# A change to a kernel

A Trainium2 kernel in raw Bass. Each change is traced through the code before it is run; then its result is given, and at the end why.

## The inputs

From the reference program:

~~~python
D_MODEL = 1024
BATCH = 1
SEQ = 1024
DEPTH = 2
DEC_BATCH = 1
DEC_SEQ = 64
PAST_LEN = 512
CHUNK = 64
WIDTH_A = 512
WIDTH_B = 512
MIX_WIDTH = WIDTH_A + WIDTH_B
SSM_GROUP_CH = 16
SSM_GROUPS = WIDTH_A // SSM_GROUP_CH
SSM_STATE = 64
POOL_WINDOWS = (2, 4, 8, 16)
POOL_GROUPS = len(POOL_WINDOWS)
POOL_GROUP_CH = WIDTH_B // POOL_GROUPS
POOL_HIST = max(POOL_WINDOWS) - 1
D_FF = 4 * D_MODEL
RMS_EPS = 1e-5
DT_MIN = 1e-3
DT_MAX = 1e-1
kernel_name = "s5_pool_hybrid_stream_step"
_drawn_inputs = setup_inputs
def setup_inputs(seed: int = 0) -> dict:
    key = jax.random.key(seed)
    ks = jax.random.split(key, 24)
    f32 = jnp.float32
    nrm = lambda k, s, sc: jax.random.normal(k, s, f32) * sc
    n_idx = jnp.arange(SSM_STATE, dtype=f32)
    lam_re = -0.5 + 0.01 * jax.random.normal(ks[5], (DEPTH, SSM_GROUPS, SSM_STATE), f32)
    lam_im = math.pi * n_idx[None, None, :] + 0.01 * jax.random.normal(ks[6], (DEPTH, SSM_GROUPS, SSM_STATE), f32)
    log_dt = jax.random.uniform(ks[7], (DEPTH, SSM_GROUPS), f32, math.log(DT_MIN), math.log(DT_MAX))
    return {
        "x_prompt": nrm(ks[0], (BATCH, SEQ, D_MODEL), 1.0),
        "x_sample": nrm(ks[1], (DEC_BATCH, DEC_SEQ, D_MODEL), 1.0),
        "state_ssm_re": nrm(ks[2], (DEPTH, DEC_BATCH, SSM_GROUPS, SSM_STATE), 0.1),
        "state_ssm_im": nrm(ks[3], (DEPTH, DEC_BATCH, SSM_GROUPS, SSM_STATE), 0.1),
        "state_pool": nrm(ks[4], (DEPTH, DEC_BATCH, POOL_HIST, WIDTH_B), 1.0),
        "g_mix": 1.0 + nrm(ks[8], (DEPTH, D_MODEL), 0.02),
        "g_ffn": 1.0 + nrm(ks[9], (DEPTH, D_MODEL), 0.02),
        "w_in": nrm(ks[10], (DEPTH, D_MODEL, MIX_WIDTH), D_MODEL ** -0.5),
        "ssm_lambda_re": lam_re,
        "ssm_lambda_im": lam_im,
        "ssm_log_dt": log_dt,
        "ssm_b_re": nrm(ks[11], (DEPTH, SSM_GROUPS, SSM_STATE, SSM_GROUP_CH), (2 * SSM_GROUP_CH) ** -0.5),
        "ssm_b_im": nrm(ks[12], (DEPTH, SSM_GROUPS, SSM_STATE, SSM_GROUP_CH), (2 * SSM_GROUP_CH) ** -0.5),
        "ssm_c_re": nrm(ks[13], (DEPTH, SSM_GROUPS, SSM_GROUP_CH, SSM_STATE), (2 * SSM_STATE) ** -0.5),
        "ssm_c_im": nrm(ks[14], (DEPTH, SSM_GROUPS, SSM_GROUP_CH, SSM_STATE), (2 * SSM_STATE) ** -0.5),
        "ssm_d": nrm(ks[15], (DEPTH, WIDTH_A), 1.0),
        "w_glu": nrm(ks[16], (DEPTH, WIDTH_A, WIDTH_A), WIDTH_A ** -0.5),
        "w_pool": nrm(ks[17], (DEPTH, POOL_GROUPS, POOL_GROUP_CH, POOL_GROUP_CH), POOL_GROUP_CH ** -0.5),
        "pool_scale": 1.0 + nrm(ks[18], (DEPTH, WIDTH_B), 0.05),
        "w_out": nrm(ks[19], (DEPTH, MIX_WIDTH, D_MODEL), MIX_WIDTH ** -0.5),
        "w_ff1": nrm(ks[20], (DEPTH, D_MODEL, D_FF), D_MODEL ** -0.5),
        "w_ff2": nrm(ks[21], (DEPTH, D_FF, D_MODEL), D_FF ** -0.5),
        "g_final": 1.0 + nrm(ks[22], (D_MODEL,), 0.02),
    }
def setup_inputs(seed=0):
    import zlib
    import numpy as np
    out = dict(_drawn_inputs(seed))
    spreads = {}
    factors = {'ssm_lambda_re': 3.14, 'ssm_c_re': 3.127, 'ssm_c_im': 3.169, 'g_final': 2.815}
    for name, (base, spread) in spreads.items():
        noise = np.random.default_rng([zlib.crc32(name.encode()), seed]).standard_normal(out[name].shape)
        drawn = base * np.exp(spread * noise) if base else spread * noise
        out[name] = __import__('jax').numpy.asarray(drawn.astype(out[name].dtype))
    for name, factor in factors.items():
        out[name] = (out[name] * factor).astype(out[name].dtype)
    return out
~~~

## The kernel

This version passes the check below. Parts that the changes do not touch are left out, as marked.

~~~python
from contextlib import ExitStack
import numpy as np
import concourse.bass as bass
from concourse import mybir
F32 = mybir.dt.float32
F32R = mybir.dt.float32r
ALU = mybir.AluOpType
ACT = mybir.ActivationFunctionType
P = 128
DM = 1024
LAYERS = 2
SEQ, DSEQ = 1024, 64
BLK = 8
JP, JS = SEQ // BLK, DSEQ // BLK
J = JP + JS
JW = J + 1
T = BLK * J
KD = DM // P
KA = 4
DFF = 4 * DM
GROUPS, CH, ST = 32, 16, 64
# ... lines 22 to 25 left out
B_WIN, B_WOB, B_GLU, B_WOA, B_FF = 0, 8, 12, 14, 18
FFC = DFF // P // KD
NB = B_FF
NSRC = B_FF + 2 * KD * FFC
NC = 2 * FFC
HT = T // 4
PT = 2 * HT
OPS = 14 + KD
# ... lines 34 to 40 stand in the diff
T_WIN, T_POOL, T_WOB, T_GLU, T_WOA, T_FF = 0, 8, 12, 20, 24, 32
NT = T_FF
# ... lines 43 to 51 left out
L_FFN, L_NEXT, L_SCALE, NLP = 0, 8, 16, 20
# ... lines 53 to 87 left out
def hybrid_trunk(nc, x_in, w_blocks, w_pool, prep_in, gain0, layer_in, dstate_in,
                 y_out, pool_out, ssm_out):
    x_hist = nc.dram_tensor("x_kept", (KD, P, T), F32, kind="Internal").ap()
# ... lines 91 to 97 left out
    with ExitStack() as ctx:
# ... lines 99 to 103 left out
        def sem(name):
            return ctx.enter_context(nc.semaphore(name))
# ... lines 106 to 116 left out
        H = KD * T
        hhi = at("h_high", H, [P, KD, T], F32R)
# ... lines 119 to 123 left out
        bhi = at("b_high", H, [P, 7, KA, HT], F32R)
        blo = at("b_low", H + 7 * KA * HT, [P, 7, KA, HT], F32R)
        F = H + 14 * KA * HT
        tf = at("t_sums", F, [P, 4, HT])
        u2 = at("u2", F, [P, HT])
        u3 = at("u3", F + HT, [P, HT])
        b1 = at("b1", F + 4 * HT, [P, PT])
        p1 = at("p1", F + 4 * HT, [P, HT])
        s1sum = at("s1", F + 6 * HT, [P, 512])
# ... lines 133 to 195 left out
        last_sq = at("last_squares", E, [P, 2, PT])
        A = R + 6144
        rms = at("rms", A, [P, T])
        late = at("dve_products_late", A, [P, 4, 4 * J])
        tr = at("work_r", A + 1088, [P, T])
        ts = at("work_s", A + 2176, [P, T])
        hr = at("hidden_r", A + 1088, [P, 2, PT])
        hsq = at("hidden_squares", A + 2176, [P, 2, PT])
        S = A + 3264
        ones = at("ones", S, [P, P])
        g0 = at("gain_0", S + 128, [P, KD])
        lp = at("layer_params", S + 136, [P, NLP])
        rmag = at("decay", S + 160, [P, GP])
# ... lines 209 to 215 stand in the diff
        wlo_made = sem("wlo_made")
        tile_done = sem("tile_done")
        tile_free = sem("tile_free")
# ... lines 219 to 224 left out
        sq_made = sem("sq_made")
        first_added = sem("first_added")
        sq_added = sem("sq_added")
        hhi_made = sem("hhi_made")
        h_made = sem("h_made")
        x_kept = sem("x_kept_s")
        rstd = sem("rstd")
        ones_set = sem("ones_set")
        dve = sem("dve_step")
# ... lines 234 to 276 left out
        b1_made = sem("b1_made")
        bhi_made = sem("bhi_made")
# ... lines 279 to 284 stand in the diff
        op_lo = sem("op_lo")
        op_done = sem("op_done")
        p1_kept = sem("p1_kept")
        u2_made = sem("u2_made")
        u3_made = sem("u3_made")
        u4_made = sem("u4_made")
        c11_made = sem("c11_made")
        c12_made = sem("c12_made")
        c21_made = sem("c21_made")
        c22_made = sem("c22_made")
        hr_made = sem("hr_made")
        hsq_made = sem("hsq_made")
        f2_free = sem("f2_free")
# ... lines 298 to 303 left out
        def f32(ap):
            return ap.bitcast(F32)
        def halves(tile, flat, also=()):
            yield (tile[:, 0:2, 0:WIDE], flat[:, 0:2 * WIDE].rearrange("p (c n) -> p c n", c=2),
                   *(a[:, 0:2 * WIDE].rearrange("p (c n) -> p c n", c=2) for a in also))
            yield (tile[:, 2, 0:2 * J], flat[:, 2 * WIDE:T], *(a[:, 2 * WIDE:T] for a in also))
        class Steps:
            def __init__(self, eng, semaphore):
                self.eng, self.sem, self.n = eng, semaphore, 0
            def __call__(self, ins):
                ins.then_inc(self.sem, 1)
                self.n += 1
            def wait(self):
                if self.n:
                    self.eng.wait_ge(self.sem, self.n)
        def operand(l, n):
            if l == LAYERS - 1 and n >= LOPS - 2:
# ... lines 321 to 327 left out
        def ff_landed(l, n):
            return 16 * (n // 4 + 1 + (l * (NB // 2 + FFB // 4) + NB // 2 if n % 4 < 2 else l * FFB // 4))
        def operand_source(n):
            i = n % OPS
            if i >= 14:
# ... lines 333 to 347 stand in the diff
        KERNELS = {9: 0, 11: 1, 12: 2, 14: 3}
        block = ctx.enter_context(nc.Block())
        @block.sync
        def _(sp):
            def fetch(b):
                l, n = divmod(b, NB)
                if b > 1:
                    sp.wait_ge(wlo_made, b - 1)
                if l and n < 2:
                    sp.wait_ge(op_lo, LOPS - 6 + 2 * n)
# ... lines 358 to 360 left out
            def fetch_ff(l, n):
# ... lines 362 to 370 left out
                first = l * NSRC + B_FF + 16 * (cc // 2)
# ... lines 372 to 404 left out
            for l in range(LAYERS):
                LB, LT = l * NB, l * NT
# ... lines 407 to 444 left out
        def _(pe):
# ... lines 446 to 498 left out
            def drives(l, q):
# ... lines 500 to 504 left out
                for g in range(4):
# ... lines 506 to 508 left out
                    for ri in range(2):
                        for gl in range(2):
                            mm = pe.matmul(out[ST * gl:ST * gl + ST, ri * J:(ri + 1) * J],
# ... lines 512 to 520 left out
            for l in range(LAYERS):
                LB, LT = l * NB, l * NT
                def first_tiles():
# ... lines 524 to 526 left out
                    for k in range(KD):
# ... lines 528 to 531 left out
                        mm = products(0, 0, k, k, hhi, hlo, k == 0, k == KD - 1)
                        if k == KD - 1:
                            mm.then_inc(tile_done, 1)
# ... lines 535 to 537 left out
                        if k:
                            products(1, 1, k - 1, k - 1, hhi, hlo, k == 1, False)
                    products(1, 1, KD - 1, KD - 1, hhi, hlo, False, True).then_inc(tile_done, 1)
                if l == 0:
                    first_tiles()
                for t in range(0 if l else 2, KD):
# ... lines 544 to 550 stand in the diff
                        if t == 1 and k == 1:
                            sum_part(2 * l, 0)
# ... lines 553 to 555 left out
                    product(t % 2, t % 2, 0, KD, hhi, hlo, ready)
# ... lines 557 to 566 left out
                for i in range(KA):
# ... lines 568 to 570 left out
                    for c, (a, b) in enumerate(CHUNKS):
                        out = ps[i % 2][:, c, 0:(b - a) * J].rearrange("p (t j) -> p t j", j=J)
                        pe.matmul(out[:, :, 0:JP], wp[:, k, :], ub[:, k, a:b, 2:2 + JP], start=True, stop=True)
                        mm = pe.matmul(out[:, :, JP:J], wp[:, k, :], ub[:, k, a:b, JP + 4:J + 4],
# ... lines 575 to 584 left out
                def carry(q):
# ... lines 586 to 592 left out
                    for u in range(4 * q, 4 * q + 4, 2):
# ... lines 594 to 599 left out
                        for i in range(2):
                            for ri in range(2):
                                for gl in range(2):
                                    rows = slice(ST * gl, ST * gl + ST)
                                    mm = pe.matmul(sm[gl][:, i * J:(i + 1) * J], cy[rows, u + i, ri, :],
# ... lines 605 to 633 left out
                for n in range(2):
                    tile_at(LT + T_GLU + n)
# ... lines 636 to 644 left out
                for n in range(KD):
                    half_tile(B_WOA, T_WOA, n, yah, yal, None if n else lambda k: pe.wait_ge(ya_made, l * KA + k + 1))
                pe.wait_ge(carry_free, l * GP + GP)
                L = l * LOPS
# ... lines 649 to 671 stand in the diff
                    wh, wl = operand(l, OPS * p + 14 + t)
# ... lines 673 to 679 stand in the diff
                    return mm
                for p in range(2 * NC):
# ... lines 682 to 693 left out
                    hid = KA * (2 * NC * l + p)
# ... lines 695 to 703 stand in the diff
                    pe.wait_ge(hid_made, hid + 3)
# ... lines 705 to 707 left out
                    for t in range(2):
# ... lines 709 to 715 stand in the diff
                        if l == 0 and t == 6 and p in KERNELS:
                            kernels(1, KERNELS[p])
            def last_products(i, ks):
                _, m, cols, out = last_tile(i)
                wh, wl = operand(1, LOPS - KD + m)
                for k in ks:
                    for n, (wt, xt) in enumerate(((wh, ghi), (wh, glo), (wl, ghi))):
                        mm = pe.matmul(out, wt[:, k * P:(k + 1) * P], xt[:, k, cols.start - PT:cols.stop - PT],
                                       start=(k == HID_ORDER[0] and n == 0), stop=(k == HID_ORDER[-1] and n == 2))
                return mm
            u = 4 * NC * LAYERS - 2
            hid = KA * (2 * NC * LAYERS - 1)
            pe.wait_ge(u4_made, u + 2)
            pe.wait_ge(c22_made, u + 2)
            pe.wait_ge(c21_made, u + 2)
            pe.wait_ge(c12_made, u + 1)
# ... lines 732 to 741 left out
            for i in range(4, 2 * KD):
                if i == 5:
                    pe.wait_ge(c12_made, u + 2)
                if i >= 6:
                    pe.wait_ge(last_free, i - 5)
                if i < KD:
                    pe.wait_ge(op_lo, LAYERS * LOPS - KD + i + 1)
# ... lines 749 to 753 left out
        def _(act):
            act.sem_inc(small_free, 2)
            def split_hi(b):
                act.wait_ge(raw_landed[b % 2], 16 * (b // NB * (NB // 2 + FFB // 4) + b % NB // 2 + 1))
                act.activation(w_parts(b)[0], raw[:, b % 2, :], ACT.Copy).then_inc(whi_made, 1)
            def ahead(b, last_tile):
                if b < LAYERS * NB:
# ... lines 761 to 774 stand in the diff
                    n = SM["sum", phase, c]
                    act.wait_ge(small_done, n + 1)
                    act.activation(rms[:, a * J:b * J], sm[n % 2][:, 0:(b - a) * J], ACT.Sqrt,
                                   scale=1.0 / DM, bias=eps_col[:, :]).then_inc(small_free, 1)
            def turns(l, q):
# ... lines 780 to 787 left out
                for ri in range(2):
                    n = SM["turn", l, q, ri]
                    act.wait_ge(small_done, n + 1)
                    act.activation(d.bt[:, :, ri, :], sm[n % 2][:, :].rearrange("p (g n) -> p g n", n=P),
                                   ACT.Copy).then_inc(small_free, 1)
# ... lines 793 to 858 left out
            for l in range(LAYERS):
                LB, LT = l * NB, l * NT
# ... lines 861 to 945 left out
                for m in range(KA):
                    act.wait_ge(tile_done, LT + T_GLU + m + 1)
                    for pt_, out in halves(ps[m % 2], (tr, ts)[m % 2][:, :]):
                        ins = act.activation(out, pt_, ACT.Sigmoid)
                    ins.then_inc(sig_made, 1)
                    if m % 2:
                        ahead(LB + B_GLU + m // 2 + 2, LT + T_GLU + m)
                    act.wait_ge(tile_free, LT + T_GLU + m + 1 + 2)
                    act.activation(yah[:, m, :], ya[:, m, :], ACT.Copy).then_inc(yah_made, 1)
                L = l * LOPS
                FT = 2 * NC * KD * l
                def high(n):
                    p, i = divmod(n, OPS)
                    if l == LAYERS - 1 and n >= LOPS - 2:
                        act.wait_ge(op_done, L + LOPS - KD)
                    elif n >= RING:
                        act.wait_ge(op_done, L + n - RING + 1)
                    else:
                        act.wait_ge(tile_done, LT + T_FF - (2 if n < 2 else 0))
                    if i < 14:
                        j, k = divmod(i, 7)
                        u = 2 * (2 * NC * l + p) + j
                        if k in (0, 3, 5):
# ... lines 969 to 995 stand in the diff
                    act.wait_ge(hr_made, n + 1)
                    if n > 1:
                        act.wait_ge(hid_made, n - 1)
# ... lines 999 to 1015 stand in the diff
                    high(n)
                for p in range(2 * NC):
# ... lines 1018 to 1028 stand in the diff
                                hidden_squares(u - 1, 1)
                                hidden_squares(u - 1, 0)
                        late_unit = p == 0 and j == 0
# ... lines 1032 to 1037 stand in the diff
                        if late_unit:
                            roots(2 * l + 1, (0, 1))
# ... lines 1040 to 1042 left out
                    if l and p == 2 * NC - 1:
                        high(LOPS - 2)
                        high(LOPS - 1)
                        break
                    if p == 0:
                        roots(2 * l + 1, (2,))
# ... lines 1049 to 1055 stand in the diff
                        if l == 0:
                            if p == ANGLES and t == 0:
# ... lines 1058 to 1060 left out
                            if p in DRIVES and t == 3:
                                turns(1, DRIVES[p])
# ... lines 1063 to 1073 stand in the diff
                            if t > 2:
                                act.wait_ge(sq_added, 21 + t - 2)
                            act.activation(last_sq[:, t % 2, :] if t else rms[:, 0:PT], x[:, t, 0:PT],
                                           ACT.Square).then_inc(sq_made, 1)
            for i in range(2 * KD):
                c, m, cols, _ = last_tile(i)
                act.wait_ge(last_free, i + 1)
                if m > 2:
                    act.wait_ge(sq_added, 28 + 7 * c + m - 2)
                act.activation(((tr, ts)[m % 2] if m else rms)[:, cols], x[:, m, cols], ACT.Square).then_inc(sq_made, 1)
# ... lines 1084 to 1091 left out
        def _(v):
# ... lines 1093 to 1104 left out
            def low_h(m, n, gain):
                v.wait_ge(hhi_made, n + 1)
                v.scalar_tensor_tensor(hlo[:, m, :], x[:, m, :], gain[:, m:m + 1], f32(hhi[:, m, :]),
                                       ALU.mult, ALU.subtract).then_inc(h_made, 1)
# ... lines 1109 to 1376 left out
            for l in range(LAYERS):
                LB, LT = l * NB, l * NT
                def win_a(t):
# ... lines 1380 to 1382 left out
                    for pt_, out, r in halves(ps[t % 2], (tr, ts)[t % 2][:, :], (rms[:, :],)):
                        ins = v.tensor_tensor(out, pt_, r, ALU.mult)
# ... lines 1385 to 1391 left out
                def win_b(t):
# ... lines 1393 to 1401 left out
                    for ch, (a, b) in (((0, 2), (0, 6)), ((2, 3), (6, 8))):
                        nt = (b - a) // (ch[1] - ch[0])
                        src = ps[t % 2][:, ch[0]:ch[1], 0:nt * J].rearrange("p c (t j) -> p c t j", j=J)
                        r = rms[:, a * J:b * J].rearrange("p (c t j) -> p c t j", t=nt, j=J)
                        dst = ub[:, k, a:b, :].rearrange("p (c t) j -> p c t j", t=nt)
                        for f, g in ((slice(0, JP), slice(2, JP + 2)), (slice(JP, J), slice(JP + 4, J + 4))):
                            ins = v.tensor_tensor(dst[:, :, :, g], src[:, :, :, f], r[:, :, :, f], ALU.mult)
                    ins.then_inc(tile_free, 1)
                    v.wait_ge(tile_free, LT + t + 1 + 2)
                    for n, e in ((0, JP), (1, J + 2)):
                        ins = v.tensor_copy(hist[:, k, :, n, :], ub[:, k, :, e:e + 2])
                    ins.then_inc(hist_made, 1)
                    if l:
                        split_lo(LB + t + 2)
                def y_b(i):
                    k = KA - 1 - i
                    v.wait_ge(ybh_made, l * KA + i + 1)
                    for pt_, out, hi in halves(ps[i % 2], ybl[:, k, :], (f32(ybh[:, k, :]),)):
# ... lines 1420 to 1429 stand in the diff
                    add_to_x(LT + T_WOB + m, m)
                    if m % 2 and m < 7:
# ... lines 1432 to 1540 left out
                L = l * LOPS
                def ff_weights(n):
# ... lines 1543 to 1545 left out
                    wa, wb = ff_raw(2 * (j % 2)), ff_raw(2 * (j % 2) + 1)
                    a11, a12, a21, a22 = wa[:, 0:512], wa[:, 512:1024], wb[:, 0:512], wb[:, 512:1024]
                    if i < 14 and k == 0:
                        for b in (8 * p + 2 * j, 8 * p + 2 * j + 1):
                            v.wait_ge(raw_landed[b % 4], ff_landed(l, b))
                        if u:
                            v.wait_ge(op_lo, L + n + 1 - (3 if j else 11 if n else 4))
                        v.tensor_tensor(s1sum[:, :], a21, a22, ALU.add).then_inc(s_made, 1)
                        v.wait_ge(s_made, 4 * u + 1)
                        v.tensor_tensor(a21, a11, a21, ALU.subtract).then_inc(s_made, 1)
                    v.wait_ge(op_hi, L + n + 1)
                    hi, lo = operand(l, n)
                    v.tensor_tensor(lo, operand_source(n), f32(hi), ALU.subtract).then_inc(op_lo, 1)
                    if i < 14 and k == 0:
                        v.wait_ge(s_made, 4 * u + 2)
                        v.wait_ge(op_lo, L + n + 1)
                        v.tensor_tensor(a11, s1sum[:, :], a11, ALU.subtract).then_inc(s_made, 1)
                    if i < 14 and k == 3:
                        v.wait_ge(s_made, 4 * u + 3)
# ... lines 1565 to 1579 stand in the diff
                    step.wait()
# ... lines 1581 to 1588 stand in the diff
                    v.tensor_tensor(blo[:, 3:7, k, :], tf[:, :, :], f32(bhi[:, 3:7, k, :]),
                                    ALU.subtract).then_inc(bt_made, 1)
                def product_done(p, j, i):
                    v.wait_ge(op_done, L + OPS * p + 7 * j + i + 1)
                def hr_free(u, i):
                    if u:
# ... lines 1595 to 1635 stand in the diff
                    if i:
                        v.wait_ge(c22_made, u + 1)
                        v.wait_ge(c21_made, u + 1)
                    else:
                        v.wait_ge(c11_made, u + 1)
                        v.wait_ge(c12_made, u + 1)
                    v.scalar_tensor_tensor(hr[:, i, :], hr[:, i, :], 0.0, rms[:, a:a + PT],
                                           ALU.max, ALU.mult).then_inc(hr_made, 1)
                def hidden_low(p, j, i):
# ... lines 1645 to 1647 left out
                    v.tensor_tensor(glo[:, m, :], hsq[:, i, :], f32(ghi[:, m, :]), ALU.subtract).then_inc(hid_made, 1)
                def more(p, i):
# ... lines 1650 to 1673 stand in the diff
                        sum_u4(0, 0)
                        more(0, 4)
                        c21(0, 0)
                        more(0, 5)
                        c12(0, 0)
# ... lines 1679 to 1690 stand in the diff
                        units = ()
                    else:
                        units = (0,)
# ... lines 1694 to 1701 stand in the diff
                        more(p, 7 * j + 3)
                        c22(p, j)
                        sum_u4(p, j)
                        more(p, 7 * j + 4)
# ... lines 1706 to 1709 left out
                        if j == 0:
                            more(p, 5)
                        hidden_low(p, j, 1)
                        if j == 0:
                            more(p, 6)
                        hidden_low(p, j, 0)
                    more(p, 12)
                    more(p, 13)
                    if l and p == 2 * NC - 1:
                        ff_weights(LOPS - 2)
                        ff_weights(LOPS - 1)
                        break
                    for t in range(KD):
                        if p == NC - 1 and t % 2 == 0:
# ... lines 1724 to 1730 stand in the diff
                        if l == 0:
# ... lines 1732 to 1740 left out
                                carry_weights(1, KERNELS[p])
# ... lines 1742 to 1748 stand in the diff
                            last_inverse(0, 2)
                        elif p == NC + 3:
                            outputs(0, PT, t, t + 1)
            for i in range(2 * KD):
                c, m, cols, out = last_tile(i)
                v.wait_ge(last_done, i + 1)
                v.tensor_tensor(x[:, m, cols], out, x[:, m, cols], ALU.add).then_inc(last_free, 1)
                if c and m == 3:
                    last_inverse(2, 3)
                if c and m > 3:
                    outputs(2 * HT, 3 * HT, 2 * (m - 4), 2 * (m - 3))
            last_inverse(3, 4)
            outputs(3 * HT, 4 * HT, 0, KD)
        @block.gpsimd
        def _(pool):
            def add_squares(phase):
                for m in range(1, KD):
                    pool.wait_ge(sq_made, 8 * phase + m + 1)
# ... lines 1767 to 1881 left out
        for wt, k0, n in ((w_out, KA, KD), (w_glu, 0, KA), (w_out, 0, KD)):
# ... lines 1883 to 1934 left out
~~~

## The check

Each version is built for the chip and then run in the instruction-level simulator with its race detector on. The run must end, and the outputs must be finite and agree with the reference within bounds. A version can fail by a data race, a semaphore race, a deadlock, NaN or inf, wrong values, a read of memory that it has not written, or a refusal by the build. The simulator fills memory that was never written with NaN and refuses most reads of bytes that still belong to an earlier tile.

## Change 1, to the kernel above

~~~diff
--- before.py
+++ after.py
@@ -34,7 +34,7 @@
 LOPS = 2 * NC * OPS
 RING = 6
 FFB = 2 * NC * 8
-UNIT = ((0, 0), (4, 2), (5, 1), (1, 0), (3, 2), (6, 1), (2, 0))
+UNIT = ((0, 0), (5, 1), (4, 2), (1, 0), (3, 2), (6, 1), (2, 0))
 WOA_ORDER = (0, 1, 4, 5, 2, 3, 6, 7)
 WOA_READY = {2: 0, 3: 1, 6: 2, 7: 3}
 HID_ORDER = (2, 0, 3, 1)
@@ -209,7 +209,8 @@
         eps_col = at("epsilon", S + 176, [P, 1])
         dd = at("d_and_init", S + 184, [P, ND])
         prep_of = [Prep(l) for l in range(LAYERS)]
-        ps = [ctx.enter_context(nc.psum_tensor(f"tile{i}", [P, 3, 512], F32)) for i in range(2)]
+        tiles = ctx.enter_context(nc.psum_tensor("tile", [P, 6, 512], F32))
+        ps = [tiles[:, 3 * i:3 * i + 3, :] for i in range(2)]
         sm = [ctx.enter_context(nc.psum_tensor(f"small{i}", [P, 512], F32)) for i in range(2)]
         raw_landed = [sem(f"raw_landed{i}") for i in range(4)]
         whi_made = sem("whi_made")
@@ -279,6 +280,9 @@
         thi_made = sem("thi_made")
         t_made = sem("t_made")
         bx_made = sem("bx_made")
+        b11hi_made = sem("b11hi_made")
+        b11_made = sem("b11_made")
+        woa_first = sem("woa_first")
         bt_made = sem("bt_made")
         s_made = sem("s_made")
         op_hi = sem("op_hi")
@@ -333,15 +337,17 @@
                 return ff_raw((i - 14) // 2)[:, 512 * (i % 2):512 * (i % 2) + 512]
             j, k = divmod(i, 7)
             wa, wb = ff_raw(2 * j), ff_raw(2 * j + 1)
-            return (wa[:, 0:512], wa[:, 0:512], wb[:, 0:512], wa[:, 512:1024], s1sum[:, :], wb[:, 512:1024],
+            return (wa[:, 0:512], wb[:, 0:512], wa[:, 0:512], wa[:, 512:1024], s1sum[:, :], wb[:, 512:1024],
                     wa[:, 512:1024])[k]
+        def bank(j, c):
+            return tiles[:, 5 * j + (1 - 2 * j) * c, 0:HT]
         def frames(p):
             return slice(p // NC * PT, p // NC * PT + PT)
         def w_parts(b):
             return whi[:, b % 2, :], wlo[:, b % 2, :]
         def last_tile(i):
             c, m = divmod(i, KD)
-            return c, m, slice(PT + c * HT, PT + c * HT + HT), ps[i % 6 // 3][:, (i + 1) % 3, 0:HT]
+            return c, m, slice(PT + c * HT, PT + c * HT + HT), tiles[:, i % 6, 0:HT]
         ANGLES, DISCRETISED = 1, 2
         ROTATIONS = {3: 0, 4: 1, 5: 2, 6: 3}
         DRIVES = {8: 0, 10: 1, 12: 2, 13: 3}
@@ -544,7 +550,7 @@
                     tile_at(LT + t)
                     block_at(LB + t)
                     if l and t < 2:
-                        pe.wait_ge(f2_free, 2 * NC * KD - 1 + t)
+                        pe.wait_ge(f2_free, 2 * NC * KD)
                     def ready(k):
                         if t == 0:
                             pe.wait_ge(h_made, l * 8 + k + 1)
@@ -649,23 +655,25 @@
                 def unit(p, j):
                     u = 2 * (2 * NC * l + p) + j
                     n0 = OPS * p + 7 * j
-                    for i, (o, bank) in enumerate(UNIT):
+                    for i, (o, c) in enumerate(UNIT):
                         wh, wl = operand(l, n0 + i)
                         pe.wait_ge(op_lo, L + n0 + i + 1)
                         if i == 0:
                             if p == 0:
                                 pe.wait_ge(tile_free, LT + T_FF - 1 + j + 2)
+                            else:
+                                pe.wait_ge(f2_free, KD * (2 * NC * l + p) - 1)
                             if u > 1:
                                 pe.wait_ge(c12_made, u - 1)
-                        if i == 1 and p:
-                            pe.wait_ge(f2_free, KD * (2 * NC * l + p) - 1 + j)
+                        if i == 2 and p:
+                            pe.wait_ge(f2_free, KD * (2 * NC * l + p))
                         if i > 2:
                             pe.wait_ge((p1_kept, u2_made, u3_made, c11_made)[i - 3], u + 1)
                         for k in range(KA):
                             if p % NC == 0 and j == 0 and i < 2:
-                                pe.wait_ge((bx_made, bt_made)[i], KA * (2 * l + p // NC) + k + 1)
+                                pe.wait_ge((b11_made, bt_made)[i], KA * (2 * l + p // NC) + k + 1)
                             for a, (wt, xt) in enumerate(((wh, bhi), (wh, blo), (wl, bhi))):
-                                mm = pe.matmul(ps[j][:, bank, 0:HT], wt[:, k * P:(k + 1) * P], xt[:, o, k, :],
+                                mm = pe.matmul(bank(j, c), wt[:, k * P:(k + 1) * P], xt[:, o, k, :],
                                                start=(k == 0 and a == 0), stop=(k == KA - 1 and a == 2))
                         mm.then_inc(op_done, 1)
                 def ff2(p, t, ks):
@@ -673,7 +681,7 @@
                     for k in ks:
                         for a, (wt, xt) in enumerate(((wh, ghi), (wh, glo), (wl, ghi))):
                             for h in range(2):
-                                mm = pe.matmul(ps[t % 2][:, 1 + h, 0:HT], wt[:, k * P:(k + 1) * P],
+                                mm = pe.matmul(tiles[:, 2 * (t % 3) + h, 0:HT], wt[:, k * P:(k + 1) * P],
                                                xt[:, k, h * HT:h * HT + HT],
                                                start=(k == HID_ORDER[0] and a == 0),
                                                stop=(k == HID_ORDER[-1] and a == 2))
@@ -695,9 +703,11 @@
                     u = 2 * (2 * NC * l + p)
                     for t in range(2):
                         pe.wait_ge(op_lo, L + OPS * p + 14 + t + 1)
-                        pe.wait_ge(u4_made, u + t + 1)
-                        pe.wait_ge(c22_made, u + t + 1)
-                        pe.wait_ge(c21_made, u + t + 1)
+                        if t == 0:
+                            pe.wait_ge(c12_made, u + 1)
+                        else:
+                            pe.wait_ge(c22_made, u + 2)
+                            pe.wait_ge(u4_made, u + 2)
                         if t == 0:
                             pe.wait_ge(hid_made, hid + 2)
                         ff2(p, t, HID_ORDER[0:2])
@@ -709,7 +719,10 @@
                         ff2(p, t, HID_ORDER[3:4]).then_inc(op_done, 1)
                     for t in range(2, KD):
                         pe.wait_ge(op_lo, L + OPS * p + 14 + t + 1)
-                        pe.wait_ge(f2_free, KD * (2 * NC * l + p) + t - 1)
+                        if t == 2:
+                            pe.wait_ge(c12_made, u + 2)
+                        else:
+                            pe.wait_ge(f2_free, KD * (2 * NC * l + p) + t - 2)
                         ff2(p, t, HID_ORDER).then_inc(op_done, 1)
                         if l == 0 and t == 3 and p in DRIVES:
                             turns(1, DRIVES[p])
@@ -761,14 +774,12 @@
                     act.wait_ge(tile_done, last_tile + 1)
                     split_hi(b)
             def finish(m, phase, gain, keep):
+                act.activation(hhi[:, m, :], x[:, m, :], ACT.Copy, scale=gain[:, m:m + 1]).then_inc(hhi_made, 1)
                 if m > 2:
                     act.wait_ge(sq_added, 7 * (phase - 1) + m - 2)
                 dst = (tr, ts)[m % 2] if m else rms
                 act.activation(dst[:, :], x[:, m, :], ACT.Square).then_inc(sq_made, 1)
-                if gain is not None:
-                    act.activation(hhi[:, m, :], x[:, m, :], ACT.Copy, scale=gain[:, m:m + 1]).then_inc(hhi_made, 1)
-                if keep is not None:
-                    act.dma_start(keep, x[:, m, :]).then_inc(x_kept, 16)
+                act.dma_start(keep, x[:, m, :]).then_inc(x_kept, 16)
             def roots(phase, parts=range(3)):
                 for c in parts:
                     a, b = CHUNKS[c]
@@ -969,27 +980,36 @@
                             b = 8 * p + 2 * j + k // 5
                             act.wait_ge(raw_landed[b % 4], ff_landed(l, b))
                         else:
-                            act.wait_ge(s_made, 4 * u + {1: 3, 2: 2, 4: 1, 6: 4}[k])
+                            act.wait_ge(s_made, 4 * u + {1: 2, 2: 3, 4: 1, 6: 4}[k])
                     else:
                         b = 8 * p + 4 + (i - 14) // 2
                         act.wait_ge(raw_landed[b % 4], ff_landed(l, b))
                     act.activation(operand(l, n)[0], operand_source(n), ACT.Copy).then_inc(op_hi, 1)
-                def b_high(s, k):
+                def b_high_1(s, k):
                     c = 2 * l + s
                     if s:
                         act.wait_ge(op_done, L + OPS * NC - KD)
                         act.wait_ge(c11_made, 2 * (2 * NC * l + NC))
                     if c or k:
                         act.wait_ge(t_made, KA * c + k)
-                    f = slice(PT * s, PT * s + PT)
-                    g1, g2 = (lp[:, L_FFN + i:L_FFN + i + 1] for i in (k, KA + k))
-                    act.activation(b1[:, :], x[:, k, f], ACT.Copy, scale=g1).then_inc(b1_made, 1)
-                    act.activation(bhi[:, 0, k, :], x[:, k, PT * s:PT * s + HT], ACT.Copy, scale=g1)
-                    act.activation(bhi[:, 1:3, k, :], x[:, KA + k, f].rearrange("p (h n) -> p h n", h=2),
-                                   ACT.Copy, scale=g2).then_inc(bhi_made, 1)
+                    act.activation(b1[:, :], x[:, k, PT * s:PT * s + PT], ACT.Copy,
+                                   scale=lp[:, L_FFN + k:L_FFN + k + 1]).then_inc(b1_made, 1)
+                    act.activation(bhi[:, 0, k, :], x[:, k, PT * s:PT * s + HT], ACT.Copy,
+                                   scale=lp[:, L_FFN + k:L_FFN + k + 1]).then_inc(b11hi_made, 1)
+                def b_high_2(s, k):
+                    act.activation(bhi[:, 1:3, k, :],
+                                   x[:, KA + k, PT * s:PT * s + PT].rearrange("p (h n) -> p h n", h=2),
+                                   ACT.Copy, scale=lp[:, L_FFN + KA + k:L_FFN + KA + k + 1]).then_inc(bhi_made, 1)
                 def t_high(s, k):
                     act.wait_ge(t_made, KA * (2 * l + s) + k + 1)
                     act.activation(bhi[:, 3:7, k, :], tf[:, :, :], ACT.Copy).then_inc(thi_made, 1)
+                def keep_p1(p, j):
+                    u = 2 * (2 * NC * l + p) + j
+                    act.wait_ge(op_done, L + OPS * p + 7 * j + 1)
+                    if u:
+                        act.wait_ge(u2_made, u)
+                        act.wait_ge(c11_made, u)
+                    act.activation(p1[:, :], bank(j, 0), ACT.Copy).then_inc(p1_kept, 1)
                 def hidden_squares(u, i):
                     n = 2 * u + (1 - i)
                     m = u % 2 + 2 * i
@@ -999,17 +1019,22 @@
                     act.activation(hsq[:, i, :], hr[:, i, :], ACT.Square).then_inc(hsq_made, 1)
                     act.activation(ghi[:, m, :], hr[:, i, :], ACT.Square).then_inc(hsq_made, 1)
                 for i, m in enumerate(WOA_ORDER):
-                    act.wait_ge(tile_free, LT + T_WOA + i + 1 + 2)
+                    act.wait_ge(woa_first, KD * l + i + 1)
                     if i in WOA_READY:
-                        b_high(0, WOA_READY[i])
-                    if i > 2:
-                        act.wait_ge(sq_added, 7 * 2 * l + i - 2)
-                    act.activation(((tr, ts)[i % 2] if i else rms)[:, :], x[:, m, :], ACT.Square).then_inc(sq_made, 1)
+                        if i < 7:
+                            b_high_1(0, WOA_READY[i])
+                        b_high_2(0, WOA_READY[i])
                     if i in (1, 3):
                         ahead(LB + B_WOA + i // 2 + 2, LT + T_WOA + i)
                     if i in WOA_READY:
                         t_high(0, WOA_READY[i])
                     if i == 6:
+                        b_high_1(0, 3)
+                    act.wait_ge(tile_free, LT + T_WOA + i + 1 + 2)
+                    if i > 2:
+                        act.wait_ge(sq_added, 7 * 2 * l + i - 2)
+                    act.activation(((tr, ts)[i % 2] if i else rms)[:, :], x[:, m, :], ACT.Square).then_inc(sq_made, 1)
+                    if i == 5:
                         high(0)
                         high(1)
                 for n in range(2, RING):
@@ -1018,11 +1043,8 @@
                     for j in range(2):
                         u = 2 * (2 * NC * l + p) + j
                         n = OPS * p + 7 * j
-                        act.wait_ge(op_done, L + n + 1)
-                        if u:
-                            act.wait_ge(u2_made, u)
-                            act.wait_ge(c11_made, u)
-                        act.activation(p1[:, :], ps[j][:, 0, 0:HT], ACT.Copy).then_inc(p1_kept, 1)
+                        if j == 0:
+                            keep_p1(p, 0)
                         for i in range(5):
                             high(n + RING + i)
                             if p == 0 and j == 1 and i == 2:
@@ -1032,6 +1054,8 @@
                         if not late_unit:
                             hidden_squares(u, 1)
                         high(n + RING + 5)
+                        if j == 0:
+                            keep_p1(p, 1)
                         if not late_unit:
                             hidden_squares(u, 0)
                         high(n + RING + 6)
@@ -1049,7 +1073,8 @@
                     for t in range(KD):
                         n = OPS * p + 14 + t + RING
                         if p == NC - 1 and t % 2 == 0:
-                            b_high(1, t // 2)
+                            b_high_1(1, t // 2)
+                            b_high_2(1, t // 2)
                             t_high(1, t // 2)
                         if n < LOPS:
                             high(n)
@@ -1063,11 +1088,14 @@
                             if p in KERNELS and t == 6:
                                 kernels(1, KERNELS[p])
                             if p == 2 * NC - 1:
+                                if t == 6:
+                                    act.wait_ge(op_done, LOPS - 2)
+                                    split_hi(NB)
                                 act.wait_ge(f2_free, KD * p + t + 1)
                                 finish(t, 2, lp[:, L_NEXT:L_NEXT + KD], x_hist[t])
-                                if t in (5, 7):
-                                    act.wait_ge(op_done, LOPS - 7 + t)
-                                    split_hi(NB + t // 2 - 2)
+                                if t == 7:
+                                    act.wait_ge(op_done, LOPS)
+                                    split_hi(NB + 1)
                         elif p == NC + 1:
                             if t == 0:
                                 act.wait_ge(f2_free, FT + NC * KD)
@@ -1420,10 +1448,12 @@
                         ins = v.scalar_tensor_tensor(out, pt_, lp[:, L_SCALE + k:L_SCALE + k + 1], hi,
                                                      ALU.mult, ALU.subtract)
                     ins.then_inc(tile_free, 1)
-                def add_to_x(n, m):
+                def add_to_x(n, m, first=None):
                     v.wait_ge(tile_done, n + 1)
-                    for pt_, xt in halves(ps[n % 2], x[:, m, :]):
+                    for i, (pt_, xt) in enumerate(halves(ps[n % 2], x[:, m, :])):
                         ins = v.tensor_tensor(xt, pt_, xt, ALU.add)
+                        if first and i == 0:
+                            ins.then_inc(first, 1)
                     ins.then_inc(tile_free, 1)
                 def wob(m):
                     v.wait_ge(x_back[m], 16 * (l + 1))
@@ -1565,15 +1595,26 @@
                         v.wait_ge(op_lo, L + n + 1)
                         v.tensor_tensor(a12, a12, a11, ALU.subtract).then_inc(s_made, 1)
                 def b_low(s, k):
+                    b_low_1(s, k)
+                    b_low_2(s, k)
+                def b_low_1(s, k):
                     c = KA * (2 * l + s) + k
-                    f = slice(PT * s, PT * s + PT)
                     x1 = x[:, k, PT * s:PT * s + HT]
-                    x2 = x[:, KA + k, f].rearrange("p (h n) -> p h n", h=2)
-                    g1, g2 = (lp[:, L_FFN + i:L_FFN + i + 1] for i in (k, KA + k))
                     v.wait_ge(b1_made, c + 1)
                     if c:
                         v.wait_ge(bt_made, c)
                     tt(tf[:, 0, :], b1[:, HT:PT], b1[:, 0:HT], ALU.subtract)
+                    v.wait_ge(b11hi_made, c + 1)
+                    v.scalar_tensor_tensor(blo[:, 0, k, :], x1, lp[:, L_FFN + k:L_FFN + k + 1], f32(bhi[:, 0, k, :]),
+                                           ALU.mult, ALU.subtract).then_inc(b11_made, 1)
+                def b_low_2(s, k):
+                    c = KA * (2 * l + s) + k
+                    f = slice(PT * s, PT * s + PT)
+                    x2 = x[:, KA + k, f].rearrange("p (h n) -> p h n", h=2)
+                    g2 = lp[:, L_FFN + KA + k:L_FFN + KA + k + 1]
+                    if s == 0:
+                        v.wait_ge(woa_first, KD * l + (3, 4, 7, 8)[k])
+                    step.wait()
                     step(v.scalar_tensor_tensor(tf[:, 2, :], x2[:, 1, :], g2, b1[:, HT:PT], ALU.mult, ALU.subtract))
                     step.wait()
                     step(v.scalar_tensor_tensor(tf[:, 1, :], x2[:, 1, :], g2, tf[:, 0, :], ALU.mult, ALU.subtract))
@@ -1581,8 +1622,6 @@
                     v.scalar_tensor_tensor(tf[:, 3, :], x2[:, 0, :], g2, tf[:, 1, :], ALU.mult,
                                            ALU.subtract).then_inc(t_made, 1)
                     v.wait_ge(bhi_made, c + 1)
-                    step(v.scalar_tensor_tensor(blo[:, 0, k, :], x1, g1, f32(bhi[:, 0, k, :]), ALU.mult, ALU.subtract))
-                    step.wait()
                     v.scalar_tensor_tensor(blo[:, 1:3, k, :], x2, g2, f32(bhi[:, 1:3, k, :]), ALU.mult,
                                            ALU.subtract).then_inc(bx_made, 1)
                     v.wait_ge(thi_made, c + 1)
@@ -1595,41 +1634,41 @@
                         v.wait_ge(hsq_made, 2 * (2 * u - 1 - i) + 2)
                 def sum_u2(p, j):
                     u = 2 * (2 * NC * l + p) + j
-                    product_done(p, j, 1)
+                    product_done(p, j, 2)
                     v.wait_ge(p1_kept, u + 1)
                     if u:
                         v.wait_ge(c12_made, u)
-                    v.tensor_tensor(u2[:, :], ps[j][:, 2, 0:HT], p1[:, :], ALU.add).then_inc(u2_made, 1)
+                    v.tensor_tensor(u2[:, :], bank(j, 2), p1[:, :], ALU.add).then_inc(u2_made, 1)
                 def sum_u3(p, j):
                     u = 2 * (2 * NC * l + p) + j
-                    product_done(p, j, 2)
+                    product_done(p, j, 1)
                     v.wait_ge(u2_made, u + 1)
                     if u:
                         v.wait_ge(c21_made, u)
-                    v.tensor_tensor(u3[:, :], ps[j][:, 1, 0:HT], u2[:, :], ALU.add).then_inc(u3_made, 1)
+                    v.tensor_tensor(u3[:, :], bank(j, 1), u2[:, :], ALU.add).then_inc(u3_made, 1)
                 def c11(p, j):
                     u = 2 * (2 * NC * l + p) + j
                     product_done(p, j, 3)
                     hr_free(u, 0)
-                    v.tensor_tensor(hr[:, 0, 0:HT], ps[j][:, 0, 0:HT], p1[:, :], ALU.add).then_inc(c11_made, 1)
+                    v.tensor_tensor(hr[:, 0, 0:HT], bank(j, 0), p1[:, :], ALU.add).then_inc(c11_made, 1)
                 def sum_u4(p, j):
                     u = 2 * (2 * NC * l + p) + j
-                    v.tensor_tensor(u2[:, :], ps[j][:, 2, 0:HT], u2[:, :], ALU.add).then_inc(u4_made, 1)
+                    v.tensor_tensor(u2[:, :], bank(j, 2), u2[:, :], ALU.add).then_inc(u4_made, 1)
                 def c22(p, j):
                     u = 2 * (2 * NC * l + p) + j
                     product_done(p, j, 4)
                     v.wait_ge(u3_made, u + 1)
                     hr_free(u, 1)
-                    v.tensor_tensor(hr[:, 1, HT:PT], ps[j][:, 2, 0:HT], u3[:, :], ALU.add).then_inc(c22_made, 1)
+                    v.tensor_tensor(hr[:, 1, HT:PT], bank(j, 2), u3[:, :], ALU.add).then_inc(c22_made, 1)
                 def c21(p, j):
                     u = 2 * (2 * NC * l + p) + j
                     product_done(p, j, 5)
-                    v.tensor_tensor(hr[:, 1, 0:HT], ps[j][:, 1, 0:HT], u3[:, :], ALU.add).then_inc(c21_made, 1)
+                    v.tensor_tensor(hr[:, 1, 0:HT], bank(j, 1), u3[:, :], ALU.add).then_inc(c21_made, 1)
                 def c12(p, j):
                     u = 2 * (2 * NC * l + p) + j
                     product_done(p, j, 6)
                     v.wait_ge(u4_made, u + 1)
-                    v.tensor_tensor(hr[:, 0, HT:PT], ps[j][:, 0, 0:HT], u2[:, :], ALU.add).then_inc(c12_made, 1)
+                    v.tensor_tensor(hr[:, 0, HT:PT], bank(j, 0), u2[:, :], ALU.add).then_inc(c12_made, 1)
                 def scaled(p, j, i):
                     u = 2 * (2 * NC * l + p) + j
                     a = p // NC * PT
@@ -1650,24 +1689,28 @@
                     if OPS * p + i + RING < LOPS:
                         ff_weights(OPS * p + i + RING)
                 for i, m in enumerate(WOA_ORDER):
-                    add_to_x(LT + T_WOA + i, m)
+                    if i == 7:
+                        b_low_1(0, 3)
+                    add_to_x(LT + T_WOA + i, m, woa_first)
                     if i in (1, 3):
                         split_lo(LB + B_WOA + i // 2 + 2)
                     if i in WOA_READY:
-                        b_low(0, WOA_READY[i])
-                    if i == 6:
+                        if i < 7:
+                            b_low_1(0, WOA_READY[i])
+                        b_low_2(0, WOA_READY[i])
+                    if i == 5:
                         ff_weights(0)
                         ff_weights(1)
                 for n in range(2, RING):
                     ff_weights(n)
                 for p in range(2 * NC):
                     if p == 0:
-                        v.wait_ge(sq_added, 7 * (2 * l + 1))
                         more(0, 0)
+                        more(0, 1)
                         sum_u2(0, 0)
-                        more(0, 1)
                         sum_u3(0, 0)
                         more(0, 2)
+                        v.wait_ge(sq_added, 7 * (2 * l + 1))
                         c11(0, 0)
                         more(0, 3)
                         c22(0, 0)
@@ -1679,12 +1722,12 @@
                         more(0, 6)
                         inverse(2 * l + 1, (0,))
                         more(0, 7)
+                        more(0, 8)
                         sum_u2(0, 1)
+                        sum_u3(0, 1)
                         inverse(2 * l + 1, (1,))
-                        sum_u3(0, 1)
                         scaled(0, 0, 1)
                         scaled(0, 0, 0)
-                        more(0, 8)
                         more(0, 9)
                         hidden_low(0, 0, 1)
                         hidden_low(0, 0, 0)
@@ -1694,8 +1737,8 @@
                     for j in (*units, 1):
                         if p or j == 0:
                             more(p, 7 * j)
+                            more(p, 7 * j + 1)
                             sum_u2(p, j)
-                            more(p, 7 * j + 1)
                             sum_u3(p, j)
                             more(p, 7 * j + 2)
                         c11(p, j)
@@ -1724,7 +1767,7 @@
                             b_low(1, t // 2)
                         v.wait_ge(op_done, L + OPS * p + 14 + t + 1)
                         xt = x[:, t, frames(p)].rearrange("p (h n) -> p h n", h=2)
-                        v.tensor_tensor(xt, ps[t % 2][:, 1:3, 0:HT], xt, ALU.add).then_inc(f2_free, 1)
+                        v.tensor_tensor(xt, tiles[:, 2 * (t % 3):2 * (t % 3) + 2, 0:HT], xt, ALU.add).then_inc(f2_free, 1)
                         more(p, 14 + t)
                         if p == 0 and t == 2:
                             inverse(2 * l + 1, (2,))
@@ -1742,7 +1785,8 @@
                             if p in KERNELS and t == 7:
                                 fix_kernel(1, KERNELS[p])
                             if p == 2 * NC - 1:
-                                low_h(t, 8 + t, lp[:, L_NEXT:L_NEXT + KD])
+                                for m in ((t - 1,) if 0 < t < 7 else (6, 7) if t else ()):
+                                    low_h(m, 8 + m, lp[:, L_NEXT:L_NEXT + KD])
                                 if t in (6, 7):
                                     split_lo(NB + t - 6)
                         elif p == NC + 2 and t == 1:
~~~

### Trace

1. Hunks in order.
 - `UNIT` swaps products 1 and 2.
 - PSUM becomes one `tiles` tensor of 6 banks, with `ps` as slices of it.
 - New semaphores are `b11hi_made`, `b11_made` and `woa_first`.
 - `operand_source` swaps k=1 and k=2. `bank(j, c)` is new and `last_tile` is renumbered.
 - PE: layer-1 `f2_free`, `unit` waits, and `ff2` on three bank pairs with new waits.
 - ACT: `finish` reordered, `high` counts, `b_high` split, `keep_p1`, squares moved, `split_hi(NB)` moved.
 - DVE: `add_to_x(first)`, `b_low` split, product order, `more` moved, `sq_added` wait later, `low_h` delayed.

2. Weights of products 1 and 2. Source k=1 is now `wb[:, 0:512]`, written by the second `s_made` step; k=2 is `wa[:, 0:512]`, written by the third. `high` waits `{1: 2, 2: 3}`, which matches. The third step overwrites a11 only after `op_lo` of k=0, and the fourth touches a12 only. DVE's low part waits on `op_hi`, so it inherits the `s_made` wait. The moving operands follow: o=5 with a21 at bank column 1, o=4 with a11 at column 2. `sum_u2` reads column 2 after product 2, and `sum_u3` reads column 1. The algebra is unchanged.

3. Banks of a unit: `5 * j + (1 - 2 * j) * c` gives 0,1,2 for j=0 and 5,4,3 for j=1. Could a rewrite meet an unread sum? Products 3 to 6 write columns 0,2,1,0 and wait on `p1_kept`, `u2_made`, `u3_made`, `c11_made`, the readers of exactly those columns. `sum_u4` follows `c22`, which waits for product 4. That closes it.

4. Banks of `ff2`: t=0 uses 0,1; t=1 uses 2,3; t=2 uses 4,5; t=3 uses 0,1; t=6 uses 0,1; t=7 uses 2,3.
 - t=0 needs c21 and c12 of j=0. `c12_made, u + 1` covers c12, and c21 precedes it on DVE in the p=0 listing; for other p those lines are left out.
 - t=1 needs bank 2 (j=0, older) and bank 3 (j=1, column 2): `c22_made` and `u4_made` at u+2.
 - t=2 needs banks 4 and 5: `c12_made, u + 2`.
 - t=3 waits count +1 (t=0 read), and t=7 waits +5 (t=4 read, banks 2,3).
 - Next unit: banks 0,1 were t=6, count `KD*(..) - 1`; bank 2 or 3 was t=7, count `KD*(..)` at i==2. Bank 5 was t=5 and bank 4 also.
 
 Each column pair has its reader awaited. Every start flag opens its own bank, so no open group loses its has_written bits, which the Trainium skill's PSUM page says would happen within one bank and quadrant.

5. Layer edges. At p=0, `tile_free` LT+33 frees tile 30 (banks 0-2), and LT+34 frees tile 31 (banks 3-5). Layer-1 tile 0 covers banks 0-2, whose last users are t=6 and t=7, so `f2_free, 2 * NC * KD` is needed and present. Final tiles use bank i%6: i=0..2 need j=0 sums, i=3 needs c22/u4 of j=1, i=4 needs c21, all awaited; i=5 needs c12 at u+2, awaited at `if i == 5`. i=6 waits `last_free` 1. Fine.

6. `woa_first` fires after the first half of `add_to_x`. Does it cover what `b_high` reads? HT=1088/4=272, PT=544. `win_b` pairs chunks (0,2) with blocks 0..6, so the first half is 816 columns with J=136. 544 < 816. Order 0,1,4,5,2,3,6,7: x4 at i=2, x5 at 3, x6 at 6, x7 at 7, matching `(3, 4, 7, 8)[k]`. `b_high_1(0, 3)` reads x3 (i=5) after count 7. Covered.

7. Is `b1` or `tf` reused early? `b_high_1(0, 3)` waits `t_made` 8l+3, after the last read of `b1` for k=2. `b_low_1(0, 3)` waits `bt_made` 8l+3 before `tf[:, 0]`. `p1` aliases `b1[:, 0:HT]`. `keep_p1(0, 0)` now may run before `b_low_2(0, 3)`, but that reads `b1[:, HT:PT]` only; the `0:HT` read precedes `b11_made`, which product 0 awaited. `u2` and `u3` alias `tf[0]` and `tf[1]`; they are written after product 2, hence after `bt_made` for all four k, and that follows `thi_made`. Products 3 onward need blo 1:3, earlier in the DVE FIFO than `bt_made`. The halves of `b1` make this safe.

8. Cycle over the WOA loop. DVE i=5: add, `ff_weights(0)` waits ACT `high(0)`, which needs `woa_first` 6, `tile_free` and `tile_done` LT+30, all available; `high(1)` needs `s_made` 2, issued before DVE waits. i=6: ACT does b_high_1/2(0,2), t_high, then `b_high_1(0, 3)` before any wait on DVE i=7. DVE i=7 takes `b1_made` 4, `b11hi_made` 4, then adds, giving count 8 to ACT. No cycle. The fetch waits are left out.

9. Cycle around `keep_p1(p, 1)`, now before `high(n + 12)`. It needs product 0 of j=1, hence `op_lo` 8 from `more(p, 1)` (issued before `sum_u2`), plus `c12_made, u - 1`, from an older unit. DVE `more(p, 6)` waits behind it but nothing it awaits needs `more(p, 6)`. `more(0, 8)` needs `high(14)`, issued before the p=0 hidden squares. `p1` overwrite waits `u2_made` and `c11_made` of the prior unit. PE lines between the two units are left out.

10. `sq_added` moved: before it DVE writes `u2`, `u3` in the F region; `hr`, aliasing `work_r`, is first written by `c11`, after the wait. Good.

11. Layer-0 tail. `low_h` lags by one: t=1..6 give m=0..5, t=7 gives 6,7; the `h_made` order is kept. ACT `finish(t)` needs only `f2_free`. `split_hi(NB)` waits `op_done` LOPS-2, met by PE t=5, which waits `f2_free` +3. `split_lo(NB)` at t=6 then completes. The `None` cases dropped from `finish`: the only printed call passes both arguments. `hhi` is still written after the `f2_free` wait.

12. Second half of frames: `b_high_1(1, k)` keeps the `op_done` and `c11_made` waits; b11 counts run 4(2l+s)+k+1 on both sides. Three semaphores are added, and PSUM stays at 8 banks.

13. Forecast: no fault is found. The riskiest new access is the early `p1` write over `b1`, closed by the disjoint `b1[:, HT:PT]` read and the `b11_made` wait. What remains open are the omitted PE and fetch lines. A pass is expected.

Verdict before the run: it passes the check (chance of passing: 85 in 100).

### Result

The version passed the check. It also gave the right result on a Trainium2 chip.

## Why change 1 passed

A near version failed with a data race:

~~~text
RaceCondition: Single-core race (core 0)
READ(x_49) without proper synchronization with prior op WRITE(x_49) which is DVE instruction #412, but this READ is only synchronized with DVE instructions through #409.
Prior Instruction I-21977 : DVE TensorTensor wait:S[tile_done]>=32 out=[dt.float32@x_49_set+7616:[[8704, 128], [1, 816]]] in=[dt.float32@tile_set+1536:[[3072, 128], [512, 2], [1, 408]], dt.float32@x_49_set+7616:[[8704, 128], [1, 816]]] op=AluOpType.add  update:S[woa_first]++1
[cut]
~~~

From that version to this one:

~~~diff
--- before.py
+++ after.py
@@ -1613,4 +1613,7 @@
                     x2 = x[:, KA + k, f].rearrange("p (h n) -> p h n", h=2)
                     g2 = lp[:, L_FFN + KA + k:L_FFN + KA + k + 1]
+                    if s == 0:
+                        v.wait_ge(woa_first, KD * l + (3, 4, 7, 8)[k])
+                    step.wait()
                     step(v.scalar_tensor_tensor(tf[:, 2, :], x2[:, 1, :], g2, b1[:, HT:PT], ALU.mult, ALU.subtract))
                     step.wait()
~~~

The easiest place to break was `b_low_2(0, 3)`. DVE writes x tile 7 in `add_to_x` at i=7 and reads it back on the same engine. The deciding rule is on the Trainium skill's VectorE page: the DRAIN does not make a same-engine read-after-write safe. The message reports such a same-engine read-after-write here.

Before the change, ACT made `b1` only after `tile_free`, so `b1_made` also ordered DVE's reads after its own add. For k = 0, 1, 2 that still holds, since `b_high_1` follows `woa_first` 3, 4 and 7. For k = 3 it is issued at i=6, so `b1_made` vouches only for `woa_first` 7, while tile 7 raises it to 8.

The line that closes this is `v.wait_ge(woa_first, KD * l + (3, 4, 7, 8)[k])`, with 8 for k = 3. The near version lacks it. Its message names the writer: `tile_done>=32` is 24+7+1, so i=7 in layer 0. Offset 7616 is 7·1088, and 816 columns is the first half, with `woa_first` as its update. The reader is not named. Likely it is the first `scalar_tensor_tensor`, on `x2[:, 1, :]`, columns 272 to 543 of that tile. The added `step.wait()` concerns step results, not this add.

The trace in hindsight. The forecast was right. Step 7 states something false: `keep_p1(0, 0)` cannot run before `b_low_2(0, 3)` reads `b1`. ACT issues it after `t_high(0, 3)`, which waits for `t_made` 8l+4, and `b_low_2(0, 3)` raises that only after its reads of `b1`. That wait already protects those reads, so the safety does not rest on the halves of `b1`, as steps 7 and 13 have it. Step 11 is too narrow in saying that `finish(t)` needs only `f2_free`: for t > 2 it also waits for `sq_added`. Step 6 came nearest to the deciding hazard: it matched the order to `(3, 4, 7, 8)[k]` and showed 544 < 816, but asked only "Does it cover what `b_high` reads?", the ACT side. DVE reading its own add at k = 3 was never raised, and step 13 named the `p1` write over `b1` as riskiest instead. Steps 4, 8, 9 and 13 leaned on left-out lines: `c21` for other p, the fetch waits, and PE between units. The pass settles those for the simulator, and the correct chip result found no harm there.

To carry over. When a producer step is issued earlier in a raw kernel, check whether its completion semaphore was also what ordered a Vector instruction after an earlier Vector write of the same bytes, and test the iteration whose issue point moved.
